# Adaptive-norm attention and pooling block followed by a 32-expert routed feed-forward layer

A Trainium2 kernel in Tile, and a series of changes to it. Each change is traced through the code, then its result is given.

The kernel computes the attention and pooling branches for 512 tokens, adds the residual, and then sends each token to its top experts out of 32. Under `tc.manual_schedule()` the expert part is written as phases `("G", j)` for gate and up products and `("D", j)` for down products, and small jobs are hooked to the steps `k` of a phase. Expert weights stream on `nc.sync` into a ring of slots made of `raw` tiles and of tags that earlier work has given up, among them `"x_1"`; token rows of the experts after the first are gathered on `nc.gpsimd` into one shared tile, and results are added back into `acc_rows`. At `front.close()` the bytes of the front pools pass to the pools `moe` (the tags in `AT_ONCE`) and `moe_rest` (all others). Tile's dependencies and slot waits order the engines, and the written order decides what each queue meets first.

## The inputs

The reference program's inputs, by name, type and shape:

~~~text
x: float32 [1, 512, 1024]
c: float32 [1, 1024]
w_ada: float32 [1, 1024, 6144]
b_ada: float32 [1, 6144]
w_in: float32 [1, 1024, 3784]
kv_norm_g: float32 [1, 128]
w_uk: float32 [1, 128, 8, 64]
w_uv: float32 [1, 128, 8, 64]
w_pool_group: float32 [1, 4, 128, 128]
pool_scale: float32 [1, 512]
w_branch_attn: float32 [1, 512, 1024]
w_branch_pool: float32 [1, 512, 1024]
w_out: float32 [1, 1024, 1024]
ln1_g: float32 [1, 1024]
ln1_b: float32 [1, 1024]
w_router: float32 [1, 1024, 32]
b_router: float32 [1, 32]
w_gate_up: float32 [1, 32, 1024, 2048]
b_gate_up: float32 [1, 32, 2048]
w_down: float32 [1, 32, 1024, 1024]
b_down: float32 [1, 32, 1024]
ln2_g: float32 [1, 1024]
ln2_b: float32 [1, 1024]
~~~

## The kernel

This version passes the check below. Parts that the changes do not touch are left out, as marked.

~~~python
from contextlib import ExitStack
from itertools import chain, cycle
import concourse.bass as bass
import concourse.tile as tile
from concourse import mybir
from concourse.masks import make_identity
from concourse._compat import with_exitstack
import concourse._compat as _compat
def _quiet(msg, *args, **kwargs):
    pass
_compat.warn_once_per_call_stack = _quiet
_compat.log.warn_once_per_call_stack = _quiet
bass.log.warn_once_per_call_stack = _quiet
F32 = mybir.dt.float32
FR = mybir.dt.float32r
BF = mybir.dt.bfloat16
I32 = mybir.dt.int32
AF = mybir.ActivationFunctionType
OP = mybir.AluOpType
AX = mybir.AxisListType
P = 128
S = 512
D = 1024
KD = D // P
NT = S // P
H = 8
HD = 64
R = 128
E = 32
FF = 1024
TOPK = 128
Q0, CK0, QI0, KI0, WI0, U0, G0 = 0, 512, 640, 1152, 1216, 1224, 1736
ALPHA = 2.0 ** 0.25
EPS = 1e-5
NEG = -3.0e38
TAKEN = -3.3e38
BIG = 1.0e30
LIMIT = 7.0
SWI = 1.702
PAD = 16
NB = 4
RAW, AHEAD = 4, 2
WO1 = 4
WARM = 14, 4, 14, 4
WARM_LAST = 13
X1_AT = 2
EARLY, LATE, VACANT = ("w_lo", "C1", "B2"), ("A0", "A1", "A2", "A3"), ("V0", "V1")
PARTS = ("w_hi", "w_lo")
ROWS = ("w_hi", "B1", "C3")
PART_TAGS = {"w_hi": ("C1", "V0", "w_lo"), "w_lo": ("V1", "A3", "B2")}
FIRST_PAIRS = ("C3", "D1", "B2")
LASTING = EARLY + LATE + ROWS
AT_ONCE = ("bias", "aT", "x_le", "p_cnt", "p_kc", "p_rank", "x_scr", "p_pick", "sl_v0", "sl_rd", "sl_un", "sl_wr0", "xTn", "oh", "pick_n", "p_mat", "perm_i", "V0", "V1")
LAST = ("wp", "usum", "relu", "dist", "wpg", "ckv", "bada", "oh_last")
KINDS = "NNNNNNNNTNNWWWWWNNNTNNWWWWNWWWNN"
FIRST, BASE = 2, 18
FIXED = slice(BASE, BASE + FIRST)
TRIPLE, WIDE, NARROW = (tuple(j for j in range(E) if KINDS[j] == kind) for kind in "TWN")
RANKED = tuple(range(FIRST)) + TRIPLE + WIDE + NARROW[FIRST:]
@with_exitstack
def tile_hybrid_block(ctx, tc, x, c, w_ada, b_ada, w_in, kv_norm_g, w_uk, w_uv, w_pool_group,
                      pool_scale, w_branch_attn, w_branch_pool, w_out, ln1_g, ln1_b, w_router,
                      b_router, w_gate_up, b_gate_up, w_down, b_down, ln2_g, ln2_b, out):
    nc = tc.nc
    x2, out2 = x[0], out[0]
    w_ada, w_in = w_ada[0], w_in[0]
    w_gate_up, b_gate_up, w_down, b_down = w_gate_up[0], b_gate_up[0], w_down[0], b_down[0]
    psum = ctx.enter_context(tc.tile_pool(name="psum", bufs=1, space=bass.MemoryType.PSUM))
    consts = ctx.enter_context(tc.tile_pool(name="consts", bufs=1))
    stream = ctx.enter_context(tc.tile_pool(name="stream", bufs=1))
    dram = ctx.enter_context(tc.tile_pool(name="dram", bufs=1, space=bass.MemoryType.DRAM))
    keep = ctx.enter_context(tc.tile_pool(name="keep", bufs=1))
    front, wp_tags = ExitStack(), chain(("wp",) + PARTS + FIRST_PAIRS, cycle(("wp",) + PARTS))
    ft = front.enter_context(tc.tile_pool(name="front", bufs=1))
    ft_last = front.enter_context(tc.tile_pool(name="front_last", bufs=1))
    ctx.enter_context(tc.manual_schedule())
    def bank(tag, shape=None, dt=F32):
        bufs = {"a": 4, "b": 2, "c": 2}[tag]
        return psum.tile(shape or [P, 512], dt, name="ps_" + tag, tag=tag, bufs=bufs)
    def raw_tile(shape):
        return stream.tile(shape, F32, name="raw", tag="raw", bufs=RAW)
    def slot(shape, tag, dt=F32, bufs=1, name=None):
        pool = stream if tag in LASTING else ft_last if tag in LAST else ft
        return pool.tile(shape, dt, name=name or tag, tag=tag, bufs=bufs)
    def kept(shape, name, dt=F32, bufs=1):
        return keep.tile(shape, dt, name=name, tag=name, bufs=bufs)
    class Feed:
        def __init__(self):
            self.queue, self.tiles, self.inflight, self.marks, self.limit = [], {}, 0, set(), RAW
        def add(self, key, load, ring=True, after=None):
            self.queue.append((key, load, ring, after))
        def pump(self):
# ... lines 93 to 99 left out
        def done(self):
            self.inflight -= 1
            self.pump()
        def mark(self, name):
            self.marks.add(name)
            self.pump()
    class Weights:
        def __init__(self, at):
            self.at = at
        def gate_up(self, rows):
            def load(w, k):
                nc.sync.dma_start(w, self.matrix(w_gate_up)[k * P:(k + 1) * P, :])
            return [lambda w, k=k: load(w, k) for k in rows]
        def matrix(self, w):
            e = self.at()
            return w[e] if isinstance(e, int) else w[bass.ds(e, 1)].rearrange("o k n -> (o k) n")
        def down(self):
            def load(w, q):
                nc.sync.dma_start(w.rearrange("p (a n) -> p a n", a=2), self.matrix(w_down)[
                    q * 2 * P:(q + 1) * 2 * P, :].rearrange("(a p) n -> p a n", p=P))
            return [lambda w, q=q: load(w, q) for q in range(KD // 2)]
    moe = {}
    def expert_of(j):
        if j < FIRST:
            return lambda: BASE + j
        box = []
        def at():
            if not box:
                box.append(nc.values_load(moe["perm_i"][0:1, j:j + 1], engines=[mybir.EngineType.SP],
# ... lines 129 to 140 left out
    def sources_of(order):
        w = [Weights(expert_of(j)) for j in range(E)]
        return [(f, KINDS[j]) for kind, j in order
                for f in (w[j].gate_up(range(KD)) if kind == "G" else w[j].down())]
    class Stream:
        def __init__(self, sources, slots, early=()):
            self.sources, self.slots, self.early = list(sources), list(slots), list(early)
            self.queue, self.held, self.parts, self.count, self.spent = [], [], 0, 0, None
            self.split_from = min(i for i, (_, kind) in enumerate(self.sources) if kind != "N")
        def load(self, more):
            for _ in range(more):
                if not self.sources:
                    return
                slot_of = self.slots[0]
                if slot_of in self.early and self.count > self.split_from - AHEAD - 2:
                    self.slots.pop(0)
                    continue
                w = slot_of()
                self.slots.append(self.slots.pop(0))
                src, kind = self.sources.pop(0)
                src(w)
                self.count += 1
                chunk = {"w": w, "whole": kind == "N", "kept": kind == "T", "done": False}
                self.queue.append(chunk)
                self.held.append(chunk)
# ... lines 166 to 170 left out
        def unsplit(self):
            return [c for c in self.queue[:AHEAD + 1] if not c["whole"] and "lo" not in c]
# ... lines 173 to 200 left out
    def raw_slot(shape=(P, 2048), dt=F32, name="raw"):
        return raw_tile(list(shape))
    def slot_at(tag):
        return lambda shape=(P, 2048), dt=F32, name="raw2": (keep if tag in ("x_0", "x_1") else stream if tag in LASTING else mp).tile(
            list(shape), dt, name=name, tag=tag, bufs=1)
    part_turn = {"w_hi": 0, "w_lo": 0}
    def part_tile(kind):
        part_turn[kind] += 1
        return slot_at(PART_TAGS[kind][part_turn[kind] % 3])(dt=FR, name=kind)
# ... lines 210 to 213 left out
    ones = consts.tile([P, 1], F32, name="ones")
# ... lines 215 to 222 left out
    def loader(shape, *parts, tile_of=raw_tile, eng=nc.sync):
        def load():
            w = tile_of(shape)
            for view, src in parts:
                eng.dma_start(view(w), src)
            return w
        return load
# ... lines 230 to 234 left out
    def ada_src(n, k):
        return w_ada[k * P:(k + 1) * P, n * 2048:(n + 1) * 2048]
# ... lines 237 to 244 left out
    def load_x(o):
        cs = slice(o * 256, (o + 1) * 256)
        for i in range(2):
            nc.sync.dma_start(x_two[i][:, :, cs], x2[2 * i * P:(2 * i + 2) * P, cs].rearrange("(t p) n -> p t n", p=P))
    ADA_SLOTS, ADA_AFTER = ("X", "Y", "X", "Y", "X", "X", "X", "X"), (-1, -1, 0, 1, 2, 4, 5, 6)
# ... lines 250 to 256 left out
    def add_cols(key, col, width=256):
        feed.add(key, loader([P, KD, width], (whole, w_in_v[:, :, col:col + width])))
# ... lines 259 to 267 left out
    def small_loads(*rows):
        def load():
            for name, shape, tag, src in rows:
                small[name] = slot(shape, tag, name=name)
                nc.sync.dma_start(small[name], src)
        return load
# ... lines 274 to 295 left out
    ident = consts.tile([P, P], F32, name="ident")
# ... lines 297 to 300 left out
    ident_b = consts.tile([P, P], BF, name="ident_b")
    nc.vector.tensor_copy(ident_b, ident)
    eps = consts.tile([P, 1], F32, name="eps")
# ... lines 304 to 311 left out
    ones_b = consts.tile([P, P], BF, name="ones_b")
    nc.vector.memset(ones_b, 1.0)
    row = consts.tile([P, 1], F32, name="row")
    nc.gpsimd.iota(row, pattern=[[0, 1]], base=0, channel_multiplier=1, allow_small_or_imprecise_dtypes=True)
    tok_b = consts.tile([P, NT, 3], BF, name="tok_b")
# ... lines 317 to 320 left out
    slots = consts.tile([P, P], BF, name="slots")
    nc.vector.tensor_scalar(slots, dist[:, S - P:], row, 1.0, op0=OP.add, op1=OP.add)
    cols = consts.tile([P, 5], F32, name="cols")
    second_half, spare, tile_of_row, fixed, small_part = (cols[:, i:i + 1] for i in range(5))
    nc.vector.tensor_scalar(second_half, row, float(P // 2), None, op0=OP.is_ge)
    same_half = consts.tile([P, 2, P // 2], BF, name="same_half")
# ... lines 327 to 329 left out
    order_row = consts.tile([P, E], F32, name="order_row")
# ... lines 331 to 338 left out
    exps = consts.tile([P, E], F32, name="exps")
    nc.gpsimd.iota(exps, pattern=[[1, E]], base=0, channel_multiplier=0, allow_small_or_imprecise_dtypes=True)
    pick_e = consts.tile([P, E], FR, name="pick_e")
    with nc.allow_low_precision("ones and zeros"):
        nc.vector.tensor_reduce(pick_e, ident.rearrange("p (i e) -> p e i", e=E), axis=AX.X, op=OP.add)
    row32 = consts.tile([P, 1], F32, name="row32")
# ... lines 345 to 347 left out
    in_tile = consts.tile([P, NT], F32, name="in_tile")
# ... lines 349 to 353 left out
    pick8 = consts.tile([40, 8], F32, name="pick8")
    nc.vector.tensor_reduce(pick8, ident[0:40, 0:40].rearrange("p (i b) -> p b i", b=8), axis=AX.X, op=OP.add)
    acc_rows = dram.tile([S + P, D], F32, name="acc_rows")
    h2_rows = dram.tile([S, D], F32, name="h2_rows")
    mod_parts = dram.tile([4, 8, 512], F32, name="mod_parts")
# ... lines 359 to 363 left out
    cpT = consts.tile([P, 12], F32, name="cpT")
# ... lines 365 to 378 left out
    def hh(k):
        return h_hi[k // 4][:, k % 4, :]
    def hl(k):
        return h_lo[k // 4][:, k % 4, :]
# ... lines 383 to 417 left out
    def split_ki(raw, view, width):
        return split(raw, view, width, nc.gpsimd)
    units = [("ki", split_ki, whole, HD + H, True)]
    def add_units(key, n=2):
        for j in range(n):
            units.append((key, split, lambda w, j=j: w[:, :, j * P:(j + 1) * P], P, j == n - 1))
    def add_wide(key, j):
        units.append((key, split, lambda w: w[:, :, j * 256:(j + 1) * 256], 256, j == 1))
# ... lines 426 to 453 left out
    def fill_pairs():
        while len(pairs) < 3 and units:
            one_pair()
    def next_pair():
        fill_pairs()
        return pairs.pop(0)
    def proj_part(ps, w, ks):
        last = KD - 1
        for part, h in ((0, hh), (1, hh), (0, hl)):
# ... lines 463 to 472 left out
    def keep_warm(n):
        ps = bank("c", [P, P])
        for _ in range(n):
            nc.tensor.matmul(ps, ident, ident, start=True, stop=True)
# ... lines 477 to 556 left out
    BUDGET, STEP_BUDGET = 3.6, 3.0
# ... lines 558 to 614 left out
    def pool_window(g, ps):
# ... lines 616 to 629 left out
        return g, pooled
    def pool_linear(g, pooled):
        o = bank("c")
        nc.tensor.matmul(o, small["wpg"][:, g, :], pooled, start=True, stop=True)
# ... lines 634 to 646 left out
    yb = [slot([P, 4, S], f"B{2 + i}", name="yb") for i in range(2)]
    def branch_part(ps, w, i, v, ks):
        cs = slice(i * P, (i + 1) * P)
        for k in ks:
# ... lines 651 to 653 left out
    def branch(w, i, v):
        ps = bank("a")
        branch_part(ps, w, i, v, range(4))
        return ps
# ... lines 658 to 675 left out
    def selected(b):
        while any(v[0] == b for v in pair_q + top_q):
            drain(0.1)
    ga = [slot([P, 4, S], tag, name="ga") for tag in ("C3", "D1")]
    def ga_tile(n):
        nc.scalar.copy(ga[n // 4][:, n % 4, :], proj())
# ... lines 682 to 737 left out
    def values(u):
# ... lines 739 to 744 left out
        nc.scalar.copy(ya_raw[:, 2 * g:2 * g + 2, b * P:(b + 1) * P], ps)
    def later_rows(v, eng=nc.sync):
        eng.dma_start(v[0:32], mod_parts.rearrange("i b q -> (i b) q"))
        eng.dma_start(v[32:40], b_ada[:, 2 * D:].rearrange("b (n q) -> (b n) q", q=512))
        return v
    def mod_row(rows, r):
        ps = bank("c")
        nc.tensor.matmul(ps, pick8[:, r:r + 1].to_broadcast([40, P]), rows, start=True, stop=True)
        return ps
# ... lines 754 to 801 left out
    for o in range(2):
        for v, src in ((a1[o], ln1_g), (b1[o], ln1_b)):
            nc.sync.dma_start(v, src[:, o * 512:(o + 1) * 512].to_broadcast([P, 512]))
    def residual(t, *engines):
        for o, eng in zip(range(2), engines or (nc.gpsimd, nc.gpsimd)):
            v = x_t[t][:, o * 512:(o + 1) * 512]
            eng.tensor_mul(v, v, a1[o])
            eng.tensor_add(v, v, b1[o])
    def keep_rows(t):
        nc.gpsimd.dma_start(acc_rows[t * P:(t + 1) * P, :], x_t[t])
    def fill_rows(r):
# ... lines 813 to 867 left out
    def scales(st):
        return scale_of(*spread_of(st))
    def spread_of(st):
# ... lines 871 to 874 left out
        return mv, rs
    def scale_of(mv, rs):
        nc.vector.reciprocal(rs[:, 0:1], rs[:, 0:1])
        nc.vector.scalar_tensor_tensor(rs[:, 1:2], mv[:, 0:1], -1.0, rs[:, 0:1], op0=OP.mult, op1=OP.mult)
        return rs
# ... lines 880 to 910 left out
    def turn_v(t, h):
        ps = bank("c", [P, 4, P])
        for k in range(4):
            nc.tensor.transpose(ps[:, k], x_t[t][:, (4 * h + k) * P:(4 * h + k + 1) * P], ident)
        nc.scalar.copy(v_T[:, 4 * h:4 * h + 4], ps)
    def route(t):
        ps = bank("b", [P, E])
        for k in range(KD):
            nc.tensor.matmul(ps, v_T[:, k], w_rt[0][:, k, :], start=(k == 0), stop=(k == KD - 1))
        return ps
    def choose(t, ps, rs):
        rl = gate[:, t, :]
        nc.vector.scalar_tensor_tensor(mask[:, t, :], rt_rows[:, 0], rs[:, 1:2], rt_rows[:, 1], op0=OP.mult, op1=OP.add)
        nc.vector.scalar_tensor_tensor(rl, ps, rs[:, 0:1], mask[:, t, :], op0=OP.mult, op1=OP.add)
        nc.vector.max(top[:, t, :], rl)
        nc.vector.tensor_copy(pick[:, t, 0:4], top[:, t, 0:4])
        nc.vector.match_replace(mask[:, t, :], pick[:, t, :], rl, TAKEN)
        nc.vector.tensor_scalar(mask[:, t, :], mask[:, t, :], TAKEN, None, op0=OP.is_equal)
        nc.vector.tensor_copy(mask_b[:, t, :], mask[:, t, :])
    def below_top(t):
        nc.vector.tensor_scalar(gate[:, t, :], gate[:, t, :], top[:, t, 0:1], None, op0=OP.subtract)
    h2_two = slot([P, 2, D], ROWS[0], name="h2")
    def h2_of(t):
        return h2_two[:, t] if t < 2 else moved[:, 3 - t]
    def expert_in(t):
        h2, halves = h2_of(t), [(slice(o * 512, (o + 1) * 512), eng) for o, eng in enumerate((nc.vector, nc.gpsimd))]
        def scaled():
            for cs, eng in halves:
                eng.tensor_mul(h2[:, cs], x_t[t][:, cs], a2[:, cs])
        def moved_by():
            for cs, eng in halves:
                eng.tensor_add(h2[:, cs], h2[:, cs], b2[:, cs])
        return scaled, moved_by
    def store_in(t):
        nc.gpsimd.dma_start(h2_rows[t * P:(t + 1) * P, :], h2_of(t))
    def slots_of(col, oh=None, narrow=False):
        oh = mt([P, NT, P], "oh", BF, bufs=NB) if oh is None else oh
        for t in range(NT):
            if narrow:
                nc.vector.tensor_scalar(oh[:, t, :].rearrange("p (i s) -> p i s", i=2), slots[:, 0:P // 2].rearrange(
                    "p (o s) -> p o s", o=1).to_broadcast([P, 2, P // 2]), col[:, t:t + 1], None, op0=OP.is_equal)
            else:
                nc.vector.tensor_scalar(oh[:, t, :], slots, col[:, t:t + 1], None, op0=OP.is_equal)
        return oh
    st = slot([P, NT, 2, 6], "negm", name="ln1_st")
    def mix_out(t, g):
        ps, (hi, lo) = bank("a", [P, 256]), wop[g]
        for k in range(KD):
            a_hi, a_lo = (mix[t][:, i, k] for i in range(2))
            nc.tensor.matmul(ps, a_hi, hi[:, k, :], start=(k == 0), stop=False)
            nc.tensor.matmul(ps, a_hi, lo[:, k, :], start=False, stop=False)
            nc.tensor.matmul(ps, a_lo, hi[:, k, :], start=False, stop=(k == KD - 1))
        cs, o, half = slice(g * 256, (g + 1) * 256), g // 2, slice((g % 2) * 256, (g % 2 + 1) * 256)
        r = slot([P, 256], ("pooled", "kiT")[g % 2], name="r")
        nc.vector.tensor_mul(r, ps, g1[o][:, half])
        nc.vector.scalar_tensor_tensor(x_t[t][:, cs], x_t[t][:, cs], ALPHA, r, op0=OP.mult, op1=OP.add)
        if g % 2:
            nc.vector.bn_stats(st[:, t, o, :], x_t[t][:, o * 512:(o + 1) * 512])
    rs = [None] * NT
    def normal_in(t):
        nc.scalar.activation(x_t[t], x_t[t], AF.Identity, scale=rs[t][:, 0:1], bias=rs[t][:, 1:2])
# ... lines 972 to 980 left out
    def place(ts, ps):
        r = slice(ts[0], ts[-1] + 1)
        nc.vector.scalar_tensor_tensor(pos1[:, r], ps, 1.0, mask[:, r], op0=OP.add, op1=OP.mult)
    def first_ones(t):
        nc.vector.tensor_scalar(oh_first[:, t - 2], slots[:, 0:P // 2], pos1[:, t, BASE:BASE + 1], None, op0=OP.is_equal)
    def both_ones(oh, t, col):
        nc.vector.tensor_scalar(oh[:, t, :].rearrange("p (i s) -> p i s", i=2), half_slots.to_broadcast([P, 2, P // 2]),
                                col, None, op0=OP.is_equal)
    def first_rows(t, ps):
        for k in range(KD):
            nc.tensor.matmul(ps[:, k % 4, k // 4 * 64:(k // 4 + 1) * 64], h2_of(t)[:, k * P:(k + 1) * P], oh_first[:, t - 2],
                             start=False, stop=(t == NT - 1 and k == KD - 1))
    first_two = {}
    oh0 = kept([P, NT, P], "oh0", BF)
    def two_places():
        first_two["ps"] = places((0, 1))
    def two_ones():
        place((0, 1), first_two["ps"])
        for t in range(2):
            both_ones(oh0, t, pos1[:, t, BASE:BASE + 1])
    def two_read():
        ps = first_two["read"] = bank("b", [P, 3])
        for t in range(2):
            nc.tensor.matmul(ps, oh0[:, t, :], tok_b[:, t, :], start=(t == 0), stop=(t == 1))
    def two_gather():
        ps = first_two["read"]
        v, rd, un, wr = (slot(sh, "f_" + tag, dt) for sh, tag, dt in (
            ([P, 3], "v", F32), ([P, 1], "rd", F32), ([P, 1], "un", F32), ([P, 1], "wr", I32)))
        nc.vector.tensor_copy(v, ps)
        nc.vector.scalar_tensor_tensor(rd, v[:, 0:1], float(P), v[:, 1:2], op0=OP.mult, op1=OP.add)
        nc.vector.tensor_scalar(un, v[:, 2:3], 1.0, spare, op0=OP.subtract, op1=OP.mult)
        nc.vector.tensor_sub(rd, rd, un)
        nc.vector.tensor_scalar(wr, rd, 2.0, second_half, op0=OP.mult, op1=OP.add)
        nc.gpsimd.indirect_dma_start(out=first_two["x"], out_offset=None, in_=h2_rows.rearrange("r (i n) -> (r i) n", i=2)[0:4 * P],
                                     in_offset=bass.IndirectOffsetOnAxis(ap=wr, axis=0),
                                     bounds_check=4 * P - 1, oob_is_err=False)
    def two_rows(ps):
        for k in range(4):
            nc.tensor.matmul(ps[:, k, :], first_two["x"][:, k * P:(k + 1) * P], ident, start=(k == 0), stop=False)
    for t in range(NT):
        if t == 2:
            router_weights()
        mix_out(t, 0)
    ws.load(2)
    for t in range(NT):
        mix_out(t, 1)
        if t == 0:
            router_rows()
        if t == NT - 1:
            ws.load(3)
            first_two["x"] = slot([P, 512], "dsel3", name="first_x")
            nc.gpsimd.memset(first_two["x"], 0.0)
        if t:
            turn_v(t - 1, 1)
            if t == NT - 1:
                two_places()
            normal_in(t - 1)
            for f in expert_in(t - 1):
                f()
            store_in(t - 1)
            if t == NT - 1:
                two_ones()
            else:
                residual(t - 1)
                keep_rows(t - 1)
        mix_out(t, 2)
        if t:
            ps = route(t - 1)
            if t == NT - 1:
                two_read()
            choose(t - 1, ps, rs[t - 1])
            if t == NT - 1:
                two_gather()
            below_top(t - 1)
        turn_v(t, 0)
        mix_out(t, 3)
        if t < NT - 1:
            ws.load(1)
            rs[t] = scales(st[:, t])
    oh_first = slot([P, 2, P // 2], "u", name="oh_first")
    third_ps = places((2,))
    turn_v(NT - 1, 1)
    rs[NT - 1] = scales(st[:, NT - 1])
    normal_in(NT - 1)
    place((2,), third_ps)
    first_ones(2)
    last_ps = route(NT - 1)
    ws.load(1)
    first_ps = bank("a", [P, 4, P])
    two_rows(first_ps)
    first_rows(2, first_ps)
    choose(NT - 1, last_ps, rs[NT - 1])
    scaled, moved_by = expert_in(NT - 1)
    scaled()
    place((NT - 1,), places((NT - 1,)))
    first_ones(NT - 1)
    moved_by()
    store_in(NT - 1)
    first_rows(NT - 1, first_ps)
    two, all4 = aux[:, 0:2, :, 4], aux[:, :, :, 3]
    nc.vector.tensor_add(two, mask_b[:, 0:2], mask_b[:, 2:4])
    nc.vector.tensor_tensor(all4, *[two[:, i:i + 1].to_broadcast([P, NT, E]) for i in range(2)], op=OP.add)
    for t in (2, 3):
        both_ones(oh0, t, pos1[:, t, BASE:BASE + 1])
    below_top(NT - 1)
    front.close()
    mp = ctx.enter_context(tc.tile_pool(name="moe", bufs=1))
    mp_rest = ctx.enter_context(tc.tile_pool(name="moe_rest", bufs=1))
    def mt(shape, tag, dt=F32, bufs=1, name=None):
        return (mp if tag in AT_ONCE else mp_rest).tile(shape, dt, name=name or tag, tag=tag, bufs=bufs)
    def read(oh, of, ps):
        for t in range(NT):
            nc.tensor.matmul(ps, oh[:, t, :], of(t), start=(t == 0), stop=(t == NT - 1))
    def rows_of(v, kind="", narrow=()):
        n = v.shape[1]
        rd = mt([P, NB], "sl_rd")[:, 0:n]
        nc.vector.scalar_tensor_tensor(rd, v[:, :, 0], float(P), v[:, :, 1], op0=OP.mult, op1=OP.add)
        un = mt([P, NB], "sl_un")[:, 0:n]
        nc.vector.tensor_scalar(un, v[:, :, 2], 1.0, spare, op0=OP.subtract, op1=OP.mult)
        wr = mt([P, NB], "sl_wr" + kind, I32, bufs=1 if kind else 3)[:, 0:n]
        nc.vector.tensor_sub(wr, rd, un)
        for lo, hi in runs_of(narrow):
            nc.vector.tensor_scalar(wr[:, lo:hi], wr[:, lo:hi], 2.0, second_half, op0=OP.mult, op1=OP.add)
        return wr
    def runs_of(flags):
        at = [i for i in range(len(flags) + 1) if (i > 0 and flags[i - 1]) != (i < len(flags) and flags[i])]
        return list(zip(at[::2], at[1::2]))
    def gates_of(v, kind=""):
        gt = mt([P, NB], "sl_gt" + kind, bufs=1 if kind else 3)[:, 0:v.shape[1]]
        nc.vector.tensor_add(gt, v[:, :, 0], v[:, :, 1])
        nc.vector.tensor_add(gt, gt, v[:, :, 2])
        return gt
    def units_of(j):
        return [(j, b) for b in range(1 + (j in TRIPLE))]
    def is_narrow(unit):
        return unit[0] in NARROW or unit[1] > 0
    units = [u for j in range(E) for u in units_of(j)]
    lists, ones_of = {}, {}
    def batch(keys, col_of, aux_of, kind="", narrow=()):
# ... lines 1120 to 1135 left out
        return [lambda i=i: ohs.append(slots_of(col_of(i), narrow=narrow[i])) for i in range(n)] + [reads, finish]
    def unit_batch(us):
        def col(i):
            j, b = units[us[i]]
            place = pos1[:, :, BASE + j] if j < FIRST else moe["place"][:, :, j]
            if b == 0:
                return place
            second = mt([P, NT], "second")
            nc.vector.tensor_scalar(second, place, float(P), None, op0=OP.subtract)
            return second
        return batch(us, col, lambda i, t: aux[:, t, units[us[i]][0], :],
                     narrow=[is_narrow(units[u]) for u in us])
    acc_halves = acc_rows.rearrange("r (i n) -> (r i) n", i=2)
    def half_T(src, pair, i):
        def turn(ps):
            for k in range(4):
                nc.tensor.transpose(ps[:, k, :], src[:, k * P:(k + 1) * P], ident)
# ... lines 1153 to 1174 left out
    def shared_tile():
        if not shared:
            shared.append(stream.tile([P, 2048], F32, name="xg", tag=ROWS[0], bufs=1))
            nc.gpsimd.memset(shared[0][:, 0:1536], 0.0)
        return shared[0]
    def gather(key, narrow, second=False):
        at = 1024 if second else 0
        assert all(at != v[0] for v in held.values())
        v = shared_tile()[:, at:at + (512 if narrow else 1024)]
        nc.gpsimd.indirect_dma_start(out=v, out_offset=None, in_=in_halves if narrow else h2_rows[:, :],
                                     in_offset=bass.IndirectOffsetOnAxis(ap=lists[key][0], axis=0),
                                     bounds_check=(2 * S if narrow else S) - 1, oob_is_err=False)
        held[key] = at, v
    def gathered(key, narrow=False, other=False):
# ... lines 1189 to 1193 left out
        return xT, [f for i in range(2) for f in half_T(v[:, i * 512:(i + 1) * 512], xT, i)]
    def three(ps, a, k, w, n, first, last):
        hi, lo = w["hi"], w["lo"]
        for j in range(4 // n):
            for part, m in ((1, hi), (0, hi), (0, lo)):
                for i in range(n):
                    cs = slice((j * n + i) * 512, (j * n + i + 1) * 512)
                    nc.tensor.matmul(ps[i], a[:, part, k + j, :], m[:, cs], start=first and j == 0 and part == 1,
                                     stop=last and j == 4 // n - 1 and m is lo)
    def both_halves(ps, a, k, w, n, first, last):
        for j in range(4 // (2 * n)):
            c, kk = (k + j) // 4, (k + j) % 4
# ... lines 1206 to 1210 left out
    def picked(j):
        return pick_e[:, BASE + j:BASE + j + 1] if j < FIRST else moe["pick"][:, j:j + 1]
    halves_pick = {}
    def pick_halves(j):
        halves_pick[j] = mt([P, P], "pick_n", FR, bufs=3)
        nc.vector.tensor_scalar(halves_pick[j], same_half, picked(j).bitcast(F32), None, op0=OP.mult)
    def add_bias(outs, sel, first):
        for out, h, col in outs:
            rows = slice(0, P) if h is None else slice(h * 2 * E, (h + 1) * 2 * E)
# ... lines 1220 to 1225 left out
    def bias_dn(ps, narrow=False):
        return [(ps[0], None, FF)] if narrow else [(ps[h], h, FF) for h in range(2)]
    def run(hooks, k):
        for f in hooks.get(k, ()):
            f()
    def products_up(pss, xTs, ws, sel, sel_halves, hooks, bias_last=False):
        wide = [len(ps) == 4 for ps in pss]
        def biases():
            for ps, w in zip(pss, wide):
                add_bias(bias_gu(ps, not w), sel if w else sel_halves, not bias_last)
# ... lines 1236 to 1245 left out
    def swiglu(ps, eng=nc.gpsimd):
# ... lines 1247 to 1257 left out
        return act
    def add_rows(y, wr, narrow=False):
        nc.gpsimd.indirect_dma_start(out=acc_halves if narrow else acc_rows[:, :], out_offset=bass.IndirectOffsetOnAxis(ap=wr, axis=0),
                                     in_=y, in_offset=None, compute_op=OP.add)
    def products_down(pss, aTs, ws, sel, sel_halves, hooks, ahead=AHEAD):
        wide = [len(ps) == 2 for ps in pss]
        for ps, w in zip(pss, wide):
# ... lines 1265 to 1270 left out
    def finish_down(pss, gts, wrs, next_to=False):
        for ps, gt, wr in zip(pss, gts, wrs):
# ... lines 1273 to 1281 left out
            add_rows(y, wr, len(ps) == 1)
    def parts3(dst, g, n):
        gf = mt([P, NT, E], "oh", bufs=NB, name="gf")[:, :, 0:n]
        nc.vector.tensor_copy(dst[:, :, :, 0], g)
        nc.vector.tensor_sub(gf, g, dst[:, :, :, 0])
        nc.vector.tensor_copy(dst[:, :, :, 1], gf)
        nc.vector.tensor_sub(gf, gf, dst[:, :, :, 1])
        nc.vector.tensor_copy(dst[:, :, :, 2], gf)
    bias, bias_in = mt([P, FF + 512], "bias", FR), mt([P, FF + 512], "aT", name="bias_in")
    def load_bias():
        for r in range(4):
            rows, h = slice(r * E, (r + 1) * E), r // 2
            nc.sync.dma_start(bias_in[rows, 0:FF].rearrange("e (q n) -> e q n", q=2), b_gate_up.rearrange(
                "e (q h n) -> e h q n", q=2, h=2)[:, h])
            nc.sync.dma_start(bias_in[rows, FF:], b_down[:, h * 512:(h + 1) * 512])
    def bias_parts():
        nc.scalar.activation(bias, bias_in, AF.Copy)
        nc.vector.scalar_tensor_tensor(bias, bias.bitcast(F32), small_part, bias_in, op0=OP.mult, op1=OP.add)
    over = {}
    def counts():
        ps = bank("c", [P, E + 1])
        nc.tensor.matmul(ps[:, 0:E], ones_b, all4[:, 0], start=True, stop=True)
        nc.tensor.matmul(ps[:, E:], all4.rearrange("p t e -> p (t e)"), ones_b[:, 0:1], start=True, stop=True)
        return ps
    def rank(ps):
        key, cnt, kc, rk = mt([P, E], "x_le"), mt([P, E], "p_cnt"), mt([P, 1], "p_kc"), mt([P, 1], "p_rank")
        nc.vector.scalar_tensor_tensor(key, ps[:, 0:E], float(E), exps, op0=OP.mult, op1=OP.subtract)
        nc.vector.tensor_scalar(key[:, FIXED], exps[:, FIXED], -1.0, float(S * E * 2), op0=OP.mult, op1=OP.add)
        nc.vector.tensor_scalar(kc, ps[:, E:], float(E), fixed, op0=OP.mult, op1=OP.max)
        nc.vector.tensor_sub(kc, kc, row32)
        scr = mt([P, E], "x_scr")
        nc.vector.scalar_tensor_tensor(scr, key, kc, ones.to_broadcast([P, E]), op0=OP.is_gt, op1=OP.mult,
                                       accum_out=rk)
        moe["pick"] = mt([P, E], "p_pick", FR)
        nc.vector.tensor_scalar(moe["pick"], order_row, rk, None, op0=OP.is_equal)
        nc.vector.tensor_copy(cnt, ps[:, 0:E])
        over["count"], over["rank"] = cnt, rk
    def permute():
        mat = mt([P, NT, E], "p_mat")
        nc.vector.tensor_tensor(mat, moe["pick"].bitcast(F32).rearrange("p (o e) -> p o e", o=1).to_broadcast([P, NT, E]),
                                in_tile.rearrange("p (t o) -> p t o", o=1).to_broadcast([P, NT, E]), op=OP.mult)
        ps = bank("c", [P, E])
        nc.tensor.matmul(ps, row32.to_broadcast([P, P]), mat[:, 0, :], start=True, stop=True)
        moe["perm_i"] = mt([P, E], "perm_i", I32)
        nc.scalar.copy(moe["perm_i"], ps)
        moe["mat"] = mat.rearrange("p t e -> p (t e)")
    def turn_lists():
        turn = []
        for i, v in enumerate((pos1, gate)):
# ... lines 1331 to 1334 left out
        moe["turned"] = turn
    def in_order():
        ps = bank("c", [P, 2, P])
        for i in range(2):
# ... lines 1339 to 1366 left out
    def extra(kind, jt):
# ... lines 1368 to 1373 left out
        def lists_of():
# ... lines 1375 to 1377 left out
            eq = mt([P, E], "x_eq")
            scr = mt([P, E], "x_scr")
            nc.vector.tensor_scalar(eq, exps, ex[:, 0:1], None, op0=OP.is_equal)
            nc.vector.scalar_tensor_tensor(scr, eq, 1.0, over["cap"], op0=OP.mult, op1=OP.mult,
                                           accum_out=ex[:, 3:4])
            nc.vector.scalar_tensor_tensor(ex[:, 2:3], ex[:, 1:2], float(P), ex[:, 3:4], op0=OP.mult, op1=OP.add)
            pv = mt([P, NT], "x_pv")
            gv = mt([P, NT], "x_gv")
            for t in range(NT):
                nc.vector.scalar_tensor_tensor(scr, pos1[:, t, :], 1.0, eq, op0=OP.mult, op1=OP.mult,
                                               accum_out=pv[:, t:t + 1])
                nc.vector.scalar_tensor_tensor(scr, gate[:, t, :], 1.0, eq, op0=OP.mult, op1=OP.mult,
                                               accum_out=gv[:, t:t + 1])
            nc.vector.tensor_scalar(pv, pv, ex[:, 2:3], None, op0=OP.subtract)
            ax = mt([P, NT, 1, 6], "x_ax", BF)
            nc.vector.tensor_copy(ax[:, :, 0, 0:3], tok_b)
            parts3(ax[:, :, :, 3:6], gv.rearrange("p (t o) -> p t o", o=1), 1)
            for f in batch([kind], lambda i: pv, lambda i, t: ax[:, t, 0, :], kind):
                f()
            sl = mt([P, 1], kind + "sl", FR)
            nc.vector.tensor_scalar(sl, row32, ex[:, 0:1], None, op0=OP.is_equal)
            return sl
        return ei, lists_of
    xT = mt([P, 4, P], "xTn")
    nc.scalar.copy(xT, first_ps)
    shared_tile()
    oh1 = slots_of(pos1[:, :, BASE + 1], narrow=True)
    pick_halves(0)
    gsum = kept([P, NT], "gsum")
    starts = {}
    def first_lists():
        ps = bank("c", [P, 2, 3])
        for i, oh in enumerate((oh0, oh1)):
            read(oh, lambda t: tok_b[:, t, :], ps[:, i, :])
        v = mt([P, 2, 3], "sl_v0")
        nc.vector.tensor_copy(v, ps)
        starts["wr"] = wr = rows_of(v, "0", [True, True])
        lists[1] = wr[:, 1:2], None
        gather(1, True)
    def first_order():
        numbers = counts()
        rank(numbers)
        ws.slots[len(vacant_slots) + X1_AT:len(vacant_slots) + X1_AT] = [x_slots[1]]
        ws.load(len(vacant_slots))
        nc.scalar.activation(gate, gate, AF.Exp)
    def all_gates():
        residual(NT - 2)
        keep_rows(NT - 2)
        for t in range(NT):
            nc.vector.scalar_tensor_tensor(gate[:, t, :], gate[:, t, :], 1.0, mask[:, t, :], op0=OP.mult,
                                           op1=OP.mult, accum_out=gsum[:, t:t + 1])
        nc.vector.reciprocal(gsum, gsum)
        for t in range(NT):
            nc.vector.tensor_scalar(gate[:, t, :], gate[:, t, :], gsum[:, t:t + 1], None, op0=OP.mult)
        parts3(aux[:, :, 0:FIRST, 3:6], gate[:, :, FIXED], FIRST)
        residual(NT - 1, nc.vector, nc.vector)
        keep_rows(NT - 1)
        starts["prows"] = later_rows(mt([40, 512], "y", name="prows"), nc.gpsimd)
        load_bias()
    def first_gates():
        ps = bank("c", [P, 2, 3])
        for i, oh in enumerate((oh0, oh1)):
            read(oh, lambda t, i=i: aux[:, t, i, 3:6], ps[:, i, :])
        v = mt([P, 2, 3], "sl_v0")
        nc.vector.tensor_copy(v, ps)
        gt = gates_of(v, "0")
        for i in range(2):
            lists[i] = starts["wr"][:, i:i + 1], gt[:, i:i + 1]
    gate2 = mt([P, D], "gate2")
    def second_gate():
        for i in range(2):
            nc.scalar.copy(gate2[:, i * 512:(i + 1) * 512], mod_row(starts["prows"], 6 + i))
    hooks = {ph: {} for ph in phases}
    def hook(ph, k, f):
        hooks[ph].setdefault(k, []).append(f)
    gathers = []
    def late_hook(*args):
        gathers.append(args)
    first_unit = {j: units.index((j, 0)) for j in range(E)}
    xTs, acts, aTs = {(0, 0): xT}, {}, {}
    def turn_steps(unit):
        fs, narrow = [], is_narrow(unit)
        def begin():
            xTs[unit], steps = gathered(units.index(unit), narrow, unit[1] > 0 or unit[0] in (1, FIRST + 1))
            fs.extend(steps)
            fs.pop(0)()
        return [begin] + [lambda: fs.pop(0)() for _ in range(1 if narrow else 3)]
    def act_steps(unit):
        fs, narrow = [], is_narrow(unit)
        def begin():
            aTs[unit] = act_pair(unit[1] > 0 or unit[0] + 1 in TRIPLE + (FIRST, E - 1), narrow)
            for i in range(1 if narrow else 2):
                fs.extend(half_T(acts[unit][i], aTs[unit], i))
            fs.pop(0)()
        return [begin] + [lambda: fs.pop(0)() for _ in range(1 if narrow else 3)]
    def spread(ph, ks, steps):
        for i, f in enumerate(steps):
            hook(ph, ks[i * len(ks) // len(steps)], f)
    for i, (kind, j) in enumerate(phases):
        before = phases[i - 1]
        if kind == "G" and j:
            at, ks = before, (0, 1, 1, 2) if before[0] == "D" else (4, 5, 5, 6)
            if j in TRIPLE:
                at, ks = ("G", j - 1), (3, 4, 4, 5, 6, 7)
            elif j - 1 in TRIPLE:
                at, ks = ("D", j - 2), (0, 1)
            spread(at, ks, [f for u in units_of(j) for f in turn_steps(u)])
            if j > 1:
                for u in units_of(j):
                    late_hook(phases[phases.index(at) - 1], 0, lambda u=u: gather(units.index(u), is_narrow(u), u[1] > 0))
        elif kind == "D" and j < E - 1:
            spread(before, (3, 4, 5, 6, 6, 7) if j in TRIPLE else (1, 2, 2, 3) if before[0] == "G" else (3,), [f for u in units_of(j) for f in act_steps(u)])
    second = unit_batch([2])
    for j, k, f in ((0, 0, first_lists), (0, 1, first_order), (0, 2, permute), (0, 2, all_gates), (0, 7, second_gate),
                    (0, 5, first_gates), (0, 6, bias_parts), (0, 6, turn_lists), (0, 7, in_order), (1, 0, second[0]), (1, 1, second[1]), (1, 2, second[2])):
        hook(("G", j), k, f)
    u = 3
    while u < len(units):
        j = units[u][0]
        us = list(range(u, min(u + NB, len(units))))
        fs = unit_batch(us)
        for k, f in zip((0, 1, 2, 3), fs[:-2]):
            hook(("G", j - 2), k, f)
        hook(("G", j - 2), 4, fs[-2])
        hook(phases[phases.index(("G", j - 2)) + 1], 0, fs[-1])
        u = us[-1] + 1
    for args in gathers:
        hook(*args)
    for j in range(1, E):
        if KINDS[j] != "W":
            hook(("G", j - 1), 2, lambda j=j: pick_halves(j))
    hook(("G", 2), 5, overflow)
    def load_sums(ys):
        for t in range(NT):
            nc.sync.dma_start(ys[t], acc_rows[t * P:(t + 1) * P, :])
    def last_turn():
        oh = ones_of[first_unit[E - 1]]()
        moe["last"] = last = mt([P, 512], "aT2", name="last")
        ps = bank("c", [P, NT, P], BF)
        for t in range(NT):
            nc.tensor.transpose(ps[:, t, :], oh[:, t, :], ident_b)
        nc.scalar.copy(last, ps.rearrange("p t s -> p (t s)"))
    def gate2_halves():
        moe["gate2"] = v = mt([P, 512], "xT2", name="gate2_rows")
        for h in range(2):
            rows = slice(h * 64, (h + 1) * 64)
            nc.scalar.copy(v[rows], gate2[rows, h * 512:(h + 1) * 512])
    hook(("G", E - 1), 3, gate2_halves)
    hook(("G", E - 1), 4, last_turn)
    for ph in phases:
        kind, j = ph
        last, us = j == E - 1, units_of(j)
        if kind == "G":
            pss = [[bank("b" if b else "a") for _ in range(2 if is_narrow((j, b)) else 4)] for _, b in us]
            products_up(pss, [xTs.pop(u) for u in us], ws, picked(j), halves_pick.get(j), hooks[ph], j == 0)
            ws.halve(1)
            for u, ps in zip(us, pss):
                acts[u] = swiglu(ps, nc.vector if last else nc.gpsimd)
            ws.fetch()
            continue
        wr, gt = zip(*[lists[units.index(u)] for u in us])
        if last:
            keep_warm(WARM_LAST)
# ... lines 1541 to 1556 left out
    nc.vector.scalar_tensor_tensor(y, pss[0][0], gt[0], moe["gate2"], op0=OP.mult, op1=OP.mult)
    def sums(t, ps):
        for i in range(2):
            nc.tensor.matmul(ps[i], ident, ys[t][:, i * 512:(i + 1) * 512], start=True, stop=False)
# ... lines 1561 to 1624 left out
_INS = ['x', 'c', 'w_ada', 'b_ada', 'w_in', 'kv_norm_g', 'w_uk', 'w_uv', 'w_pool_group', 'pool_scale',
        'w_branch_attn', 'w_branch_pool', 'w_out', 'ln1_g', 'ln1_b', 'w_router', 'b_router',
        'w_gate_up', 'b_gate_up', 'w_down', 'b_down', 'ln2_g', 'ln2_b']
_OUTS = [((1, 512, 1024), 'float32')]
def kernel(**inputs):
# ... lines 1630 to 1634 left out
    for name in _INS:
        a = np.ascontiguousarray(inputs[name])
        arrays[f"in_{name}_dram"] = a
        args.append(nc.dram_tensor(f"in_{name}_dram", a.shape, mybir.dt.from_np(a.dtype),
                                   kind="ExternalInput").ap())
    for i, (shape, dtype) in enumerate(_OUTS):
        args.append(nc.dram_tensor(f"out_{i}_dram", shape, mybir.dt.from_np(np.dtype(dtype)),
# ... lines 1642 to 1647 left out
~~~

## The check

Each version is built for the chip and then run in the instruction-level simulator with its race detector on. The run must end, and the outputs must be finite and agree with the reference within bounds. A version can fail by a data race (a PSUM bank conflict among them), a semaphore race, a deadlock, NaN or inf, wrong values, a read of memory that it has not written, or a refusal by the build. The simulator fills memory that was never written with NaN and refuses most reads of bytes that still belong to an earlier tile. Tile gives a tile its slot at its first write; tiles of one tag take their slots in the order in which the code first writes them, while other ready work may be reordered; a deadlock over slots is found when the kernel is built.

## Change 1, to the kernel above

~~~diff
--- before.py
+++ after.py
@@ -1443,10 +1443,10 @@
         gt = gates_of(v, "0")
         for i in range(2):
             lists[i] = starts["wr"][:, i:i + 1], gt[:, i:i + 1]
-    gate2 = mt([P, D], "gate2")
+    prows, gate2 = later_rows(mt([40, 512], "y", name="prows"), nc.gpsimd), mt([P, D], "gate2")
     def second_gate():
         for i in range(2):
-            nc.scalar.copy(gate2[:, i * 512:(i + 1) * 512], mod_row(starts["prows"], 6 + i))
+            nc.scalar.copy(gate2[:, i * 512:(i + 1) * 512], mod_row(prows, 6 + i))
     hooks = {ph: {} for ph in phases}
     def hook(ph, k, f):
         hooks[ph].setdefault(k, []).append(f)
~~~

The change issues a `prows` load into a `"y"` tile before the phases and has `second_gate` read that tile, while `all_gates` keeps its own `prows` load. Two things are to be checked: whether the `"y"` slot can serve both `prows` tiles when `all_gates` writes before `second_gate` reads, and whether every front tile under the `"y"` bytes has its last read ahead of the early load.

Both `mt([40, 512], "y", name="prows")` calls ask for tag `"y"` with the default `bufs=1`. The early tile is read by `second_gate` at step 7 of `("G", 0)`, and the load in `all_gates` comes at step 2, so that second write must wait five steps for the slot. It stands behind `keep_rows(NT - 1)`, and the queue has to get that far first.

The tags written ahead of the residuals in `all_gates`, from `xTn` and `oh` to `p_mat` and `perm_i`, are all in `AT_ONCE`; `"y"` is not. So `prows` lies in `moe_rest`, and that split points to front bytes still in use there by `a1` and `b1`, which both `residual` calls in `all_gates` have yet to read. The early load waits for them on `nc.gpsimd`; the Trainium skill, in its DMA page, puts such a wait on the issuing sequencer. `residual(NT - 2)` and `keep_rows(NT - 2)` are behind it on that queue. `x_two[1]`, tokens of tiles 2 and 3, keeps the only `"x_1"` slot, and the weight load given `x_slots[1]` waits forever.

Verdict: it deadlocks.

Result: the version deadlocked.

~~~text
DeadlockException: Deadlock detected!
Tile raw2_3599 (needed by I-3600, InstDMACopy from kernel.py::118) is waiting for a slot of tag 'x_1' of pool 'keep' (bufs=1); all of that tag's slots are held by x_1_87.
If the tiles on a line above must be live at the same time, raise bufs= for their tag or give some of them another tag.
  line 1643, in kernel: with tile.TileContext(nc) as tc:
~~~

## Change 2, to the kernel above

This one passes the check and is taken as given; a later change starts from it.

~~~diff
--- before.py
+++ after.py
@@ -1400,53 +1400,41 @@
         return ei, lists_of
     xT = mt([P, 4, P], "xTn")
     nc.scalar.copy(xT, first_ps)
-    shared_tile()
-    oh1 = slots_of(pos1[:, :, BASE + 1], narrow=True)
+    numbers = counts()
+    rank(numbers)
+    ws.slots[len(vacant_slots) + X1_AT:len(vacant_slots) + X1_AT] = [x_slots[1]]
+    ws.load(len(vacant_slots))
+    permute()
+    residual(NT - 2)
+    keep_rows(NT - 2)
+    residual(NT - 1, nc.vector, nc.vector)
+    keep_rows(NT - 1)
+    nc.scalar.activation(gate, gate, AF.Exp)
+    ps = bank("c", [P, 1, 3])
+    read(oh0, lambda t: tok_b[:, t, :], ps[:, 0, :])
+    v = mt([P, 1, 3], "sl_v0")
+    nc.vector.tensor_copy(v, ps)
+    wr0 = rows_of(v, "0", [True])
+    load_bias()
+    gsum = kept([P, NT], "gsum")
+    for t in range(NT):
+        nc.vector.scalar_tensor_tensor(gate[:, t, :], gate[:, t, :], 1.0, mask[:, t, :], op0=OP.mult,
+                                       op1=OP.mult, accum_out=gsum[:, t:t + 1])
+    nc.vector.reciprocal(gsum, gsum)
+    for t in range(NT):
+        nc.vector.tensor_scalar(gate[:, t, :], gate[:, t, :], gsum[:, t:t + 1], None, op0=OP.mult)
+    parts3(aux[:, :, 0:FIRST, 3:6], gate[:, :, FIXED], FIRST)
     pick_halves(0)
-    gsum = kept([P, NT], "gsum")
-    starts = {}
-    def first_lists():
-        ps = bank("c", [P, 2, 3])
-        for i, oh in enumerate((oh0, oh1)):
-            read(oh, lambda t: tok_b[:, t, :], ps[:, i, :])
-        v = mt([P, 2, 3], "sl_v0")
+    def first_gates():
+        ps = bank("c", [P, 1, 3])
+        read(oh0, lambda t: aux[:, t, 0, 3:6], ps[:, 0, :])
+        v = mt([P, 1, 3], "sl_v0")
         nc.vector.tensor_copy(v, ps)
-        starts["wr"] = wr = rows_of(v, "0", [True, True])
-        lists[1] = wr[:, 1:2], None
-        gather(1, True)
-    def first_order():
-        numbers = counts()
-        rank(numbers)
-        ws.slots[len(vacant_slots) + X1_AT:len(vacant_slots) + X1_AT] = [x_slots[1]]
-        ws.load(len(vacant_slots))
-        nc.scalar.activation(gate, gate, AF.Exp)
-    def all_gates():
-        residual(NT - 2)
-        keep_rows(NT - 2)
-        for t in range(NT):
-            nc.vector.scalar_tensor_tensor(gate[:, t, :], gate[:, t, :], 1.0, mask[:, t, :], op0=OP.mult,
-                                           op1=OP.mult, accum_out=gsum[:, t:t + 1])
-        nc.vector.reciprocal(gsum, gsum)
-        for t in range(NT):
-            nc.vector.tensor_scalar(gate[:, t, :], gate[:, t, :], gsum[:, t:t + 1], None, op0=OP.mult)
-        parts3(aux[:, :, 0:FIRST, 3:6], gate[:, :, FIXED], FIRST)
-        residual(NT - 1, nc.vector, nc.vector)
-        keep_rows(NT - 1)
-        starts["prows"] = later_rows(mt([40, 512], "y", name="prows"), nc.gpsimd)
-        load_bias()
-    def first_gates():
-        ps = bank("c", [P, 2, 3])
-        for i, oh in enumerate((oh0, oh1)):
-            read(oh, lambda t, i=i: aux[:, t, i, 3:6], ps[:, i, :])
-        v = mt([P, 2, 3], "sl_v0")
-        nc.vector.tensor_copy(v, ps)
-        gt = gates_of(v, "0")
-        for i in range(2):
-            lists[i] = starts["wr"][:, i:i + 1], gt[:, i:i + 1]
-    gate2 = mt([P, D], "gate2")
+        lists[0] = wr0, gates_of(v, "0")
+    prows, gate2 = later_rows(mt([40, 512], "y", name="prows"), nc.gpsimd), mt([P, D], "gate2")
     def second_gate():
         for i in range(2):
-            nc.scalar.copy(gate2[:, i * 512:(i + 1) * 512], mod_row(starts["prows"], 6 + i))
+            nc.scalar.copy(gate2[:, i * 512:(i + 1) * 512], mod_row(prows, 6 + i))
     hooks = {ph: {} for ph in phases}
     def hook(ph, k, f):
         hooks[ph].setdefault(k, []).append(f)
@@ -1487,9 +1475,9 @@
                     late_hook(phases[phases.index(at) - 1], 0, lambda u=u: gather(units.index(u), is_narrow(u), u[1] > 0))
         elif kind == "D" and j < E - 1:
             spread(before, (3, 4, 5, 6, 6, 7) if j in TRIPLE else (1, 2, 2, 3) if before[0] == "G" else (3,), [f for u in units_of(j) for f in act_steps(u)])
-    second = unit_batch([2])
-    for j, k, f in ((0, 0, first_lists), (0, 1, first_order), (0, 2, permute), (0, 2, all_gates), (0, 7, second_gate),
-                    (0, 5, first_gates), (0, 6, bias_parts), (0, 6, turn_lists), (0, 7, in_order), (1, 0, second[0]), (1, 1, second[1]), (1, 2, second[2])):
+    first, second = unit_batch([1]), unit_batch([2])
+    for j, k, f in ((0, 0, first[0]), (0, 0, first[1]), (0, 1, first[2]), (0, 1, lambda: gather(1, True)), (0, 2, first_gates), (0, 3, second_gate),
+                    (0, 5, bias_parts), (0, 6, turn_lists), (0, 7, in_order), (1, 0, second[0]), (1, 1, second[1]), (1, 2, second[2])):
         hook(("G", j), k, f)
     u = 3
     while u < len(units):
~~~

## Change 3, on top of change 2

~~~diff
--- before.py
+++ after.py
@@ -1035,22 +1035,24 @@
             if t == NT - 1:
                 two_places()
             normal_in(t - 1)
-            for f in expert_in(t - 1):
-                f()
-            store_in(t - 1)
+            scaled, moved_by = expert_in(t - 1)
             if t == NT - 1:
                 two_ones()
+                scaled()
             else:
+                scaled()
+                moved_by()
+                store_in(t - 1)
                 residual(t - 1)
                 keep_rows(t - 1)
         mix_out(t, 2)
+        if t == NT - 1:
+            two_read()
+            two_gather()
+            moved_by()
+            store_in(t - 1)
         if t:
-            ps = route(t - 1)
-            if t == NT - 1:
-                two_read()
-            choose(t - 1, ps, rs[t - 1])
-            if t == NT - 1:
-                two_gather()
+            choose(t - 1, route(t - 1), rs[t - 1])
             below_top(t - 1)
         turn_v(t, 0)
         mix_out(t, 3)
@@ -1438,10 +1440,8 @@
     hooks = {ph: {} for ph in phases}
     def hook(ph, k, f):
         hooks[ph].setdefault(k, []).append(f)
-    gathers = []
-    def late_hook(*args):
-        gathers.append(args)
     first_unit = {j: units.index((j, 0)) for j in range(E)}
+    listed = {2: (phases.index(("G", 1)), 2)}
     xTs, acts, aTs = {(0, 0): xT}, {}, {}
     def turn_steps(unit):
         fs, narrow = [], is_narrow(unit)
@@ -1461,6 +1461,7 @@
     def spread(ph, ks, steps):
         for i, f in enumerate(steps):
             hook(ph, ks[i * len(ks) // len(steps)], f)
+    turned = {}
     for i, (kind, j) in enumerate(phases):
         before = phases[i - 1]
         if kind == "G" and j:
@@ -1470,9 +1471,7 @@
             elif j - 1 in TRIPLE:
                 at, ks = ("D", j - 2), (0, 1)
             spread(at, ks, [f for u in units_of(j) for f in turn_steps(u)])
-            if j > 1:
-                for u in units_of(j):
-                    late_hook(phases[phases.index(at) - 1], 0, lambda u=u: gather(units.index(u), is_narrow(u), u[1] > 0))
+            turned[j] = phases.index(at), ks[-1]
         elif kind == "D" and j < E - 1:
             spread(before, (3, 4, 5, 6, 6, 7) if j in TRIPLE else (1, 2, 2, 3) if before[0] == "G" else (3,), [f for u in units_of(j) for f in act_steps(u)])
     first, second = unit_batch([1]), unit_batch([2])
@@ -1487,10 +1486,14 @@
         for k, f in zip((0, 1, 2, 3), fs[:-2]):
             hook(("G", j - 2), k, f)
         hook(("G", j - 2), 4, fs[-2])
-        hook(phases[phases.index(("G", j - 2)) + 1], 0, fs[-1])
+        after = phases.index(("G", j - 2)) + 1
+        hook(phases[after], 0, fs[-1])
+        listed.update({v: (after, 0) for v in us})
         u = us[-1] + 1
-    for args in gathers:
-        hook(*args)
+    for j in range(2, E):
+        for u in units_of(j):
+            p, k = max(turned[j - 1], listed.get(units.index(u), (0, 0)))
+            hook(phases[p], k, lambda u=u: gather(units.index(u), is_narrow(u), u[1] > 0))
     for j in range(1, E):
         if KINDS[j] != "W":
             hook(("G", j - 1), 2, lambda j=j: pick_halves(j))
~~~

The change moves `two_read` and `two_gather` ahead of `choose` and of one `store_in`, and places each expert gather after the previous expert's turn and its own list. Two things are to be checked: whether each `gather` runs before its own `turn_steps` and after its half of the shared tile is read, and whether `two_gather` reads only `h2_rows` already stored.

`turned[j]` records a step at or after the last one at which expert `j` is transposed, and `listed` the step of the hook that finishes a list. The gather of `j` is hooked at the later of `turned[j - 1]` and its list, and appended after both, so the transposes reading offset 0 precede it; only a second unit uses 1024. Its own turn is later: `at` lies at or after `("G", j - 1)`, which consumes the turn of `j - 1`; for experts 9 and 20 it is `("D", j - 2)`, after `("G", j - 2)` where the triple was turned. Batches start at experts 3, 7, 10, 14, 18, 21, 25 and 29, none of them 9 or 20, and finish at step 0 no later than `("G", j - 1)`, whose turns start at step 3 or 4. Expert 2's list is ready at step 2 of `("G", 1)`.

`two_gather` reads `[0:4 * P]` half rows of `h2_rows`, which is 256 rows, tiles 0 and 1. `store_in(0)` and `store_in(1)` run at `t` 1 and 2. The delayed `store_in(2)` writes rows 256 to 383, outside that view.

Verdict: it passes the check.

Result: the version passed the check.

## Change 4, to the kernel above

~~~diff
--- before.py
+++ after.py
@@ -1432,7 +1432,6 @@
         parts3(aux[:, :, 0:FIRST, 3:6], gate[:, :, FIXED], FIRST)
         residual(NT - 1, nc.vector, nc.vector)
         keep_rows(NT - 1)
-        starts["prows"] = later_rows(mt([40, 512], "y", name="prows"), nc.gpsimd)
         load_bias()
     def first_gates():
         ps = bank("c", [P, 2, 3])
@@ -1443,10 +1442,10 @@
         gt = gates_of(v, "0")
         for i in range(2):
             lists[i] = starts["wr"][:, i:i + 1], gt[:, i:i + 1]
-    gate2 = mt([P, D], "gate2")
+    prows, gate2 = later_rows(mt([40, 512], "y", name="prows"), nc.gpsimd), mt([P, D], "gate2")
     def second_gate():
         for i in range(2):
-            nc.scalar.copy(gate2[:, i * 512:(i + 1) * 512], mod_row(starts["prows"], 6 + i))
+            nc.scalar.copy(gate2[:, i * 512:(i + 1) * 512], mod_row(prows, 6 + i))
     hooks = {ph: {} for ph in phases}
     def hook(ph, k, f):
         hooks[ph].setdefault(k, []).append(f)
~~~

The change moves the `prows` load from near the end of `all_gates` to before the phases, beside the allocation of `gate2`. Two things are to be checked: whether the `"y"` bytes are free of front tiles, such as `a1` and `b1`, that `residual` reads later on the same queue, and whether `prows` keeps its slot until `second_gate` has read it.

The load of `prows` now stands ahead of every hook of `("G", 0)`, on `nc.gpsimd`. Its tag `"y"` is missing from `AT_ONCE`, where each tag written ahead of the residuals in `all_gates` is found, so the tile belongs to `moe_rest`, and that split points to bytes still in use there by what the residuals read, `a1` and `b1`. Their last readers are `residual(NT - 2)` and `residual(NT - 1, nc.vector, nc.vector)`, both in `all_gates` at step 2. The circle is short: the load waits for `residual(NT - 2)`, and `residual(NT - 2)`, a `nc.gpsimd` job, waits behind the load. The Trainium skill's DMA page has the issuing sequencer, not the DMA engines, do that waiting.

As for the slot, one `prows` load remains and `second_gate` reads it at step 7, so its tile would keep the slot until then; that read never comes.

With `residual` and `keep_rows` stopped, `x_two[1]` still holds the one slot of `"x_1"`. `first_order` puts `x_slots[1]` into the weight ring, and the expert load that takes it on `nc.sync` has no slot to get.

Verdict: it deadlocks.

Result: the version deadlocked.

~~~text
DeadlockException: Deadlock detected!
Tile raw2_3596 (needed by I-3597, InstDMACopy from kernel.py::118) is waiting for a slot of tag 'x_1' of pool 'keep' (bufs=1); all of that tag's slots are held by x_1_87.
If the tiles on a line above must be live at the same time, raise bufs= for their tag or give some of them another tag.
  line 1642, in kernel: with tile.TileContext(nc) as tc:
~~~

## Change 5, to the kernel above

~~~diff
--- before.py
+++ after.py
@@ -50,7 +50,7 @@
 PART_TAGS = {"w_hi": ("C1", "V0", "w_lo"), "w_lo": ("V1", "A3", "B2")}
 FIRST_PAIRS = ("C3", "D1", "B2")
 LASTING = EARLY + LATE + ROWS
-AT_ONCE = ("bias", "aT", "x_le", "p_cnt", "p_kc", "p_rank", "x_scr", "p_pick", "sl_v0", "sl_rd", "sl_un", "sl_wr0", "xTn", "oh", "pick_n", "p_mat", "perm_i", "V0", "V1")
+AT_ONCE = ("bias", "aT", "x_le", "p_cnt", "p_kc", "p_rank", "x_scr", "p_pick", "sl_v0", "sl_rd", "sl_un", "sl_wr0", "xTn", "p_mat", "perm_i", "V0", "V1")
 LAST = ("wp", "usum", "relu", "dist", "wpg", "ckv", "bada", "oh_last")
 KINDS = "NNNNNNNNTNNWWWWWNNNTNNWWWWNWWWNN"
 FIRST, BASE = 2, 18
~~~

The change takes `"oh"` and `"pick_n"` out of `AT_ONCE`, so their tiles are allocated from `moe_rest` instead of `moe`. Two things are to be checked: whether the front tiles under their new bytes are fully read before `oh1` and `pick_halves(0)` write there, and whether the other `moe` and `moe_rest` tiles, at their shifted addresses, still start only on released bytes.

`oh1 = slots_of(pos1[:, :, BASE + 1], narrow=True)` and `pick_halves(0)` write on `nc.vector` right after `front.close()`. The tags left outside `AT_ONCE` in the kernel above, such as `"y"`, `"sl_gt0"` and `"gate2"`, are first written after `keep_rows(NT - 1)`, an order that points to `a1` and `b1` lying under `moe_rest`. With `"oh"` there too, the write of `oh1` waits for the last read of those tiles, which includes `residual(NT - 1, nc.vector, nc.vector)` at step 2 of `("G", 0)`. That job is behind `oh1` on the vector queue, and the Trainium skill's PSUM page calls this queue strict FIFO. The circle is closed on one engine.

The move takes 4 × 1024 bytes of `"oh"` and 3 × 512 of `"pick_n"` out of `moe`, so other tiles shift by up to 5632 bytes; the circle needs none of them.

`first_lists` reads `oh1` on TensorE at step 0, so `("G", 0)` stops there. The chunks waiting in the four `raw` slots stay unread, and the next weight load into `raw` finds no free slot.

Verdict: it deadlocks.

Result: the version deadlocked.

~~~text
DeadlockException: Deadlock detected!
Tile raw_3540 (needed by I-3541, InstDMACopy from kernel.py::118) is waiting for a slot of tag 'raw' (without tag= or offset=, a tile's tag is its name) of pool 'stream' (bufs=4); all of that tag's slots are held by raw_2713, raw_2715, raw_2717, raw_3537.
If the tiles on a line above must be live at the same time, raise bufs= for their tag or give some of them another tag.
  line 1643, in kernel: with tile.TileContext(nc) as tc:
~~~
